# A change to a kernel

A Trainium2 kernel in raw Bass. Each change is traced through the code before it is run; then its result is given, and at the end why.

## The inputs

From the reference program:

~~~python
D_MODEL = 1024
BATCH = 1
SEQ = 128
DEPTH = 2
DEC_BATCH = 1
DEC_SEQ = 512
PAST_LEN = 128
GRID_W = 64
N_BRANCH = 4
BR_W = 512
H_A = 4
DK_A = 128
DV_A = 128
CHUNK = 64
CONV_K = 3
HY_BANDS = 16
HY_EMB = 1 + 2 * HY_BANDS
HY_FF = 64
H_C = 4
DH_C = 128
WIN_R = 8
WIN_C = 16
H_D = 4
DQK_D = 64
DV_D = 128
Q_BLOCK = 128
ROPE_BASE = 10000.0
EPS = 1e-6
N_A = 4 * BR_W + 4 * H_A
N_B = 4 * BR_W
N_C = 4 * BR_W
N_D = 4 * BR_W
N_IN = N_A + N_B + N_C + N_D
kernel_name = 'hybrid_prefix_diffusion_trunk_step'
~~~

The reference program's inputs, by name, type and shape:

~~~text
x_prompt: float32 [1, 128, 1024]
x_sample: float32 [1, 512, 1024]
state_gdn: float32 [1, 2, 2, 4, 128, 128]
cache_nat_kv: float32 [1, 2, 2, 4, 128, 128]
cache_diff_kv: float32 [1, 2, 2, 4, 128, 128]
c: float32 [1, 1024]
c_ctx: float32 [1024]
w_mod: float32 [2, 1024, 3072]
b_mod: float32 [2, 3072]
g_pre: float32 [2, 1024]
g_post: float32 [2, 1024]
w_in: float32 [2, 1024, 8208]
gdn_conv: float32 [2, 3, 1536]
gdn_a_log: float32 [2, 2, 4]
gdn_dt_bias: float32 [2, 2, 4]
gdn_norm: float32 [2, 128]
hy_conv: float32 [2, 3, 1536]
hy_w1: float32 [2, 33, 64]
hy_b1: float32 [2, 64]
hy_w2: float32 [2, 64, 64]
hy_b2: float32 [2, 64]
hy_w3: float32 [2, 64, 1024]
hy_b3: float32 [2, 1024]
hy_decay: float32 [2, 1024]
hy_skip: float32 [2, 2, 512]
nat_rpb: float32 [2, 4, 15, 31]
diff_lam: float32 [2, 4, 64]
diff_norm: float32 [2, 128]
w_branch: float32 [2, 4, 512, 1024]
w_merge: float32 [2, 1024, 4096]
b_merge: float32 [2, 4096]
w_out: float32 [2, 1024, 1024]
~~~

## The kernel

This version passes the check below. Parts that the changes do not touch are left out, as marked.

~~~python
import concourse.bass as bass
from concourse import mybir
from contextlib import ExitStack
import math
import numpy as np
DEPTH, D, NT, SAMPLE, PROMPT = 2, 1024, 640, 512, 128
HALF = NT // 2
TILES, KT, HEADS, W = 5, 8, 4, 128
GRID_W, WIN_R, WIN_C = 64, 8, 16
BANDS, HY_EMB, HY_FF = 16, 33, 64
EPS = 1e-6
LEVELS = 7
FRONT = 10
# ... lines 14 to 28 left out
def program(nc, I, O):
# ... lines 30 to 32 left out
    with ctx:
        def sb(name, shape, dt=f32):
            return ctx.enter_context(nc.sbuf_tensor(name, [shape[0], int(np.prod(shape[1:]))], dt))
# ... lines 36 to 41 left out
        h_hi, h_lo = (sb(n, [128, KT, NT], f32r) for n in ("h_hi", "h_lo"))
        h_hi_v, h_lo_v = view(h_hi, KT, NT), view(h_lo, KT, NT)
        raw_t = sb("raw", [128, MOD_RING, KT, 128])
        raw = view(raw_t, MOD_RING, KT, 128)
        w_hi_t, w_lo_t = (sb(n, [128, SPLITS, KT, 128], f32r) for n in ("w_hi", "w_lo"))
        w_hi, w_lo = view(w_hi_t, SPLITS, KT, 128), view(w_lo_t, SPLITS, KT, 128)
        y_hi_t, y_lo_t = (sb(n, [128, HEADS, NT], f32r) for n in ("y_hi", "y_lo"))
        y_hi, y_lo = view(y_hi_t, HEADS, NT), view(y_lo_t, HEADS, NT)
        merged_t = sb("merged", [128, KT, NT])
        merged = view(merged_t, KT, NT)
        tmp640 = sb("tmp640", [128, NT])
        ident, ones = sb("ident", [128, 128]), sb("ones", [128, 128])
        tri_t, strict_t = sb("tri", [128, 2, 128]), sb("strict", [128, 2, 128])
        tri, strict = view(tri_t, 2, 128), view(strict_t, 2, 128)
        level_t = sb("level", [128, 128], u8)
        level = view(level_t, 2, 64)
        blocks_t = sb("blocks", [128, 36])
        lower_16, own_16 = blocks_t[:, 0:32], blocks_t[:, 32:36]
        ident_64 = sb("ident_64", [128, 64])
        dist, w_dist = sb("dist", [128, TILES]), sb("w_dist", [128, 3])
        neg_half = sb("neg_half", [128, 16])
        tri_mid_t = sb("tri_mid", [128, 2, 128])
        tri_mid = view(tri_mid_t, 2, 128)
        fold_16 = sb("fold_16", [32, 16])
        small_t = sb("small", [128, DEPTH * HEADS, NSMALL])
        small = view(small_t, DEPTH * HEADS, NSMALL)
        vecs_t = sb("vecs", [128, DEPTH, NVEC])
        vecs = view(vecs_t, DEPTH, NVEC)
        cond_raw, cond_t = sb("cond_raw", [128, KT * 2]), sb("cond", [128, KT, 32])
        cond = view(cond_t, KT, 32)
        mods_t = sb("mod", [128, DEPTH, 24, 2])
        mods = view(mods_t, DEPTH, 24, 2)
        mod_rows_t = sb("mod_rows", [128, 2, 128])
        mod_rows = view(mod_rows_t, 2, 128)
        g_scale_t = sb("g_scale", [128, KT, 2])
        g_scale = view(g_scale_t, KT, 2)
        lam_in = sb("lam_in", [128, 256])
        lam_s = sb("lam_s", [128, 8])
        ab_w = sb("ab_w", [128, KT, 16])
        ab_both_t = sb("ab_both", [128, KT, 32], f32r)
        ab_both = view(ab_both_t, KT, 32)
        ab_s = sb("ab_s", [128, 10, 40])
        hid_t = sb("hid", [65, NT])
        hy_w12 = sb("hy_w12", [HY_FF, 2 * HY_FF])
        hid_tmp_t = sb("hid_tmp", [HY_FF, 2, NT])
        gate_sg_t = sb("gate_sg", [128, 2, NT])
        gate_sg = view(gate_sg_t, 2, NT)
# ... lines 89 to 95 stand in the diff
            def __init__(self, at=0):
                self.at = at
            def take(self, *dims):
                n = int(np.prod(dims))
# ... lines 100 to 104 left out
        M = ctx.enter_context(nc.psum_tensor("mix", [128, 2048], f32))
# ... lines 106 to 113 left out
            def at(self, layer, n):
                return layer * (self.per * self.step) + n * self.step + self.first
        def held(eng):
            eng.sem_inc(passed[eng.engine.name], 1)
# ... lines 118 to 155 left out
        A_fmm, A_fev = per_unit("A_front_mm", FRONT), per_unit("A_front_out", FRONT)
        A_rn = per_unit("A_rn")
        A_oss, A_orn = per_unit("A_oss"), per_unit("A_orn")
        A_dm, A_rest = per_unit("A_masked", 2), per_unit("A_rest")
        A_own, A_lat = per_unit("A_own_blocks", 3), per_unit("A_lat")
        A_relay = per_unit("A_relay", 6, step=16)
        A_relay_pool = per_unit("A_relay_pool", 4, step=16)
        A_q, A_qn, A_d, A_x = per_unit("A_q", 4), per_unit("A_qn", 6), per_unit("A_d", 4), per_unit("A_x", 5)
# ... lines 164 to 207 left out
        A_tmv = a.take(2 * TILES, 128)
        gate_alt = view(area, 2, NT, at=a.at - 2 * NT)
        D32, X16 = a.take(2, TILES, 32), a.take(TILES, 4, 16)
        kq = a.take(3, SP1)
        tile = lambda t: slice(CONV_TILE[t], CONV_TILE[t] + 128)
        dec = a.take(2, TILES, 128)
        decTs = [a.take(2, TILES, 128) for _ in range(2)]
# ... lines 215 to 217 left out
        XT = a.take(2, TILES, 128)
# ... lines 219 to 223 left out
        Rk, Rv, kd = (view(merged_t, 2, TILES, 128, at=i * 2 * NT) for i in range(3))
        o_tm = view(merged_t, TILES, 128, at=6 * NT)
        gram = view(gate_sg_t, TILES, 2, 128)
# ... lines 227 to 235 left out
        SP_TILES = 3
        def blocks_in(eng, t, sig):
            eng.dma_start(Z_t[8 * t:8 * t + 8, :], C16[:, t, :]).then_inc(sig.sem, sig.step)
# ... lines 239 to 243 left out
        QUARTERS = tuple((slice(32 * i, 32 * i + 32), slice(32 * (i % 2), 32 * (i % 2) + 32)) for i in range(4))
        JOIN_ORDER = (0, 1, 3, 4, 2, 6, 7, 5, 9, 8, 10, 11)
        JOIN_BRANCH = (20, 23, 25, 27)
# ... lines 247 to 253 stand in the diff
        Fi_t, Fi_p = [b_.take(2, 2, 129) for _ in range(2)], b_.take(2, 128)
        hid_eo = b_.take(4, 128)
        B_c = b_.take(3, SP1)
# ... lines 257 to 274 left out
        bias = c_.take(4, SAMPLE)
# ... lines 276 to 293 left out
        def banks(p, at=0):
# ... lines 295 to 325 left out
        def begin(eng, i):
# ... lines 327 to 329 left out
            eng.drain().then_inc(started, 1)
# ... lines 331 to 335 left out
        def _(sp):
# ... lines 337 to 345 left out
            for layer in range(DEPTH):
# ... lines 347 to 374 left out
                def relay(h):
                    sp.wait_ge(A_own.sem, A_own.at(layer, 3 * h + 2))
# ... lines 377 to 379 left out
                    sp.wait_ge(A_own.sem, A_own.at(layer, 3 * h + 3))
# ... lines 381 to 423 left out
        def _(pool):
            P = nc.gpsimd
            P.memset(neg_half[:, :], -0.5)
            held(pool)
            P.drain()
# ... lines 429 to 431 left out
            def power(layer, start_sig, n_wait, done_sig, cols, at=0):
                pool.wait_ge(start_sig.sem, start_sig.at(layer, n_wait))
                held(pool)
                P.tensor_tensor(stat[:, at:at + cols], stat[:, at:at + cols], neg_half[:, 0:cols], ALU.pow).then_inc(done_sig.sem, done_sig.step)
            def load_small(layer):
                pool.dma_start(hy_w12[0:HY_FF, :], I["w12"][layer, :, :]).then_inc(layer_in2[2].sem, layer_in2[2].step)
                pool.dma_start(feat[:, :], I["feat"]).then_inc(layer_in2[3].sem, layer_in2[3].step)
                pool.dma_start(lam_in[:, :], I["lam"][layer, :, :].to_broadcast([128, 256])).then_inc(layer_in2[0].sem, layer_in2[0].step)
                pool.dma_start(ab_w[:, :], I["ab_w"][layer, :, :]).then_inc(layer_in2[1].sem, layer_in2[1].step)
            for layer in range(DEPTH):
                if layer == 0:
                    power(layer, x_sq, 1, x_rn, 5)
                    for dst, src in ((dist, I["dist"]), (tri_t, I["tri"]), (ones, I["ones"]), (strict_t, I["strict"]), (small_t, I["small"])):
# ... lines 445 to 454 left out
                P.memset(pads, 0.0).then_inc(pad_zero.sem, pad_zero.step)
# ... lines 456 to 469 left out
                def pt(out, a_, b_):
                    return P.tensor_tensor(out, a_, b_, ALU.mult)
                def A_both(v):
                    return v.unsqueeze(1).to_broadcast([128, 2, TILES, 128])
                def A_mask(mask):
                    return mask.unsqueeze(2).to_broadcast([128, 2, TILES, 128])
                def A_head(i, h):
# ... lines 477 to 510 stand in the diff
                    pool.wait_ge(A_oss.sem, A_oss.at(layer, h + 1))
                    held(pool)
                    P.tensor_tensor(root, root, neg_half[:, 0:5], ALU.pow)
                    held(pool)
                    P.drain()
                    pt(root, root, rn_q(h)).then_inc(A_orn.sem, A_orn.step)
# ... lines 517 to 520 left out
                def A_store_done(h):
                    pool.wait_ge(A_s_out.sem, A_s_out.at(layer, h + 1))
                    held(pool)
                    P.drain().then_inc(A_stored.sem, A_stored.step)
# ... lines 525 to 527 left out
                for h in range(HEADS):
# ... lines 529 to 533 left out
                    pool.wait_ge(A_own.sem, A_own.at(layer, 3 * h + 3))
                    held(pool)
                    P.drain()
                    for t in range(SP_TILES, TILES):
# ... lines 538 to 543 stand in the diff
                    P.memset(o_tm, 0.0).then_inc(A_rest.sem, A_rest.step)
                    if h:
                        A_store_done(h - 1)
                    if h < HEADS - 1:
# ... lines 548 to 568 left out
                pool.dma_start(dec_abs, I["decay"][layer, :, :].rearrange("o (a b) -> o a b", a=4).to_broadcast([128, 4, 256])).then_inc(layer_in2[4].sem, layer_in2[4].step)
# ... lines 570 to 577 left out
                with pool.Fori(0, HEADS) as h:
                    pool.wait_ge(C["mx"].sem, C["mx"].at(layer, h * 5))
                    held(pool)
                    for r in range(SAMPLE // GRID_W):
                        e = int(r > 0)
                        at = GRID_W * (WIN_R - 2 + e - r)
                        src = I["bias"][layer, h, 64 * e:64 * e + 64, at:at + SAMPLE]
                        pool.dma_start(bias[16 * r:16 * r + 16, :, :], src.rearrange("(b i) c -> i b c", b=4)).then_inc(C["bias"].sem, C["bias"].step)
# ... lines 586 to 595 left out
                    P.drain().then_inc(C["stored"].sem, C["stored"].step)
# ... lines 597 to 618 left out
                for h in range(HEADS):
# ... lines 620 to 628 left out
                    P.drain().then_inc(Dd["stored"].sem, Dd["stored"].step)
# ... lines 630 to 654 left out
        def _(pe):
# ... lines 656 to 685 left out
            for layer in range(DEPTH):
# ... lines 687 to 820 left out
                def A_front(h, u):
# ... lines 822 to 825 left out
                    if FRONT * h + u >= 2:
                        pe.wait_ge(A_fev.sem, A_fev.at(layer, FRONT * h + u - 1))
# ... lines 828 to 849 left out
                def A_level_q(h):
                    pe.wait_ge(A_su.sem, A_su.at(layer, 5 * h))
                    if h < HEADS - 1:
                        pe.wait_ge(A_fev.sem, A_fev.at(layer, FRONT * (h + 1) + 3))
                    for d in range(2):
                        if d == 0:
                            pe.wait_ge(A_x.sem, A_x.at(layer, 5 * h + 1))
# ... lines 857 to 875 left out
                def A_mid_q(h):
                    pe.wait_ge(A_x.sem, A_x.at(layer, 5 * h + 3))
# ... lines 878 to 890 left out
                def A_last_q(h):
                    pe.wait_ge(A_x.sem, A_x.at(layer, 5 * h + 4))
# ... lines 893 to 907 left out
                def A_levels(h):
# ... lines 909 to 934 left out
                    pe.wait_ge(A_x.sem, A_x.at(layer, 5 * h + 5))
# ... lines 936 to 1177 left out
                with pe.Fori(0, HEADS) as h:
# ... lines 1179 to 1203 left out
                    for m in range(5):
# ... lines 1205 to 1213 left out
                        if m:
                            pe.wait_ge(C["pt"].sem, C["pt"].at(layer, h * 5 + m))
# ... lines 1216 to 1220 left out
                    pe.wait_ge(C["pt"].sem, C["pt"].at(layer, h * 5 + 5))
# ... lines 1222 to 1234 left out
                def D_step(i):
# ... lines 1236 to 1241 left out
                    if mixes:
                        pe.wait_ge(Dd["pt"].sem, Dd["pt"].at(layer, 9 * h + min(2 * m + 2, 9)))
# ... lines 1244 to 1382 left out
        def _(act):
# ... lines 1384 to 1388 left out
            A.drain()
# ... lines 1390 to 1399 left out
            for layer in range(DEPTH):
# ... lines 1401 to 1404 left out
                def modulated(k, src):
# ... lines 1406 to 1408 left out
                    A.activation(gate_sg[:, k % 2, 0:SAMPLE], src[:, 0:SAMPLE], ACT.Identity,
                                 scale=g_scale[:, k, 0:1], bias=mods[:, layer, k, 0:1])
                    A.activation(gate_sg[:, k % 2, SAMPLE:NT], src[:, SAMPLE:NT], ACT.Identity,
                                 scale=g_scale[:, k, 1:2], bias=mods[:, layer, k, 1:2]).then_inc(ht_raw.sem, ht_raw.step)
# ... lines 1413 to 1456 left out
                def A_hi(u):
                    split_hi(layer, base(0) + u, u)
# ... lines 1459 to 1461 left out
                def A_take(h, j):
                    to_pad(A_conv, h, j, A_block(h, j), pads[:, (3 * h + j) % 2], 1)
# ... lines 1464 to 1473 left out
                def A_front(h, u):
                    act.wait_ge(A_fmm.sem, A_fmm.at(layer, FRONT * h + u + 1))
                    src = lambda n, at=0: M[:, 512 * (u % 2) + 128 * at:512 * (u % 2) + 128 * (at + n)].rearrange("p (t c) -> p t c", c=128)
                    decT = decTs[h % 2]
                    def apart(d, t, at):
                        col = 40 * AB_NEG_MID + 20 * d + 5 * h + t
                        return A.activation(decT[:, d, t, :], src(1, at)[:, 0, :], ACT.Abs, bias=ab_s[:, col:col + 1])
                    def squares(i, sums, t, at):
                        return A.activation(A_c[:, i, tile(t)], src(1, at)[:, 0, :], ACT.Square, accum_out=sums[:, t:t + 1])
# ... lines 1483 to 1485 left out
                    elif u == 2:
                        for d in range(2):
                            apart(d, 4, d)
                        A.drain()
                        last = A.activation(decT, decT, ACT.Exp, scale=-1.0)
# ... lines 1491 to 1508 stand in the diff
                        last = copy(A_tmv[:, 5:9, :], src(4))
# ... lines 1510 to 1519 stand in the diff
                    act.wait_ge(A_relay_pool.sem, A_relay_pool.at(layer, 4 * h + 4))
                    for m in range(4):
                        last = A.activation(XY[:, 2:4, :, 16 * m:16 * m + 16], X16[:, :, 2:4, :].rearrange("p t s j -> p s t j"), ACT.Copy, scale=own_16[:, m:m + 1])
# ... lines 1523 to 1530 left out
                def A_last(h):
# ... lines 1532 to 1536 left out
                    act.wait_ge(A_x.sem, A_x.at(layer, 5 * h + 4))
                    for c in SIDES:
                        last = copy(XT[c, :, :, c], Y[c])
                    last.then_inc(A_qn.sem, A_qn.step)
                ab = lambda i: ab_s[:, 40 * i:40 * i + 40]
                def join_gate(g):
# ... lines 1543 to 1545 left out
                    elif g == 0:
                        act.wait_ge(A_dm.sem, A_dm.at(layer, 2 * HEADS))
                        act.wait_ge(A_lat.sem, A_lat.at(layer, HEADS))
                    elif g == 2:
                        act.wait_ge(A_rest.sem, A_rest.at(layer, HEADS))
                    slot = (gate_alt if g & 2 else gate_sg)[:, g % 2, :]
                    taken(A.activation(halves(slot), banks(psum_a[g % 2]), ACT.Sigmoid,
                                       bias=vecs[:, layer, V_BMERGE + g:V_BMERGE + g + 1]))
                A_take(0, 0)
                A_hi(2)
                if layer == 0:
                    lam_exp(0)
                else:
                    A_take(0, 1)
                act.wait_ge(ab_v.sem, ab_v.at(layer, 1))
                A.activation(ab(9), ab(7), ACT.Exp, scale=-1.0)
                A.activation(exp_alog[:, :], vecs[:, layer, V_ALOG:V_ALOG + 8], ACT.Exp)
                A.activation(ab(8), ab(8), ACT.Exp, scale=-1.0)
                A.drain()
                A.activation(ab(8), ab(8), ACT.Ln, bias=1.0).then_inc(ab_l.sem, ab_l.step)
                if layer:
                    A_hi(3)
                    A_silu(0)
                else:
                    A_take(0, 1)
# ... lines 1571 to 1574 left out
                if layer == 0:
                    A_hi(3)
                    A_silu(0)
                A_take(0, 2)
                for u in range(6):
                    A_front(0, u)
# ... lines 1581 to 1589 stand in the diff
                    more = h < HEADS - 1
                    if more:
                        A_take(h + 1, 0)
                        A_hi(4 * h + 6)
# ... lines 1594 to 1609 stand in the diff
                    if not more:
                        join_gate(1)
                        A_hi(19)
                    A_spread(h)
                    A_level(h)
                    if more:
                        A_take(h + 1, 2)
                        A_hi(4 * h + 8)
                        A_silu(h + 1)
                    A_mid(h)
                    A_last(h)
                    act.wait_ge(A_wt_mm.sem, A_wt_mm.at(layer, h + 1))
                    copy(Qn[:, :, 0:4, :], M[:, 0:1024].rearrange("p (d t c) -> p d t c", d=2, t=4), -1.0).then_inc(A_wt.sem, A_wt.step)
# ... lines 1623 to 1632 stand in the diff
                            join_gate(2)
                            A_hi(20)
                        if not more and n == 2:
                            sine(layer, 0)
                        if not more and n == 4:
                            join_gate(3)
                            A_hi(21)
                A.drain()
                def merge(b):
                    def pair(i, q, end):
                        n = i * 6 + (base(b) + HEADS * UNIT + 3 * q)
                        step = i * 4 + (8 * b + 2 * q)
                        for s in range(2):
                            act.wait_ge(block_done.sem, block_done.at(layer, n + s + 1))
                            act.wait_ge(merged_step.sem, merged_step.at(layer, step + s - 1))
                            taken(A.activation(halves(gate_sg[:, s, :]), banks(psum_a[s]), ACT.Sigmoid,
                                               bias=vecs[:, layer, bass.ds(i * 4 + (V_BMERGE + 8 * b + 2 * q + s), 1)]))
# ... lines 1650 to 1662 left out
                A_hi(22)
                sine(layer, 1)
                join_gate(4)
                A_hi(23)
                join_gate(5)
                A_hi(24)
                join_rows(0)
                A_hi(25)
                join_gate(6)
                A_hi(26)
                join_rows(1)
                A_hi(27)
                join_gate(7)
                A_hi(28)
                join_rows(2)
                A_hi(29)
                A_hi(30)
# ... lines 1680 to 1694 left out
                def B_gate(h):
# ... lines 1696 to 1698 left out
                    A.drain()
# ... lines 1700 to 1764 left out
                with act.Fori(0, HEADS) as h:
# ... lines 1766 to 1773 left out
                    for m in range(5):
# ... lines 1775 to 1777 left out
                        if m < 4:
                            copy(PT[:, m].rearrange("p t c -> p (t c)"), M[:, 1024:1408]).then_inc(C["pt"].sem, C["pt"].step)
                        else:
                            copy(PTp, M[:, 1536:1664]).then_inc(C["pt"].sem, C["pt"].step)
# ... lines 1782 to 1804 left out
                def D_probs(i):
                    m = i % 5
                    cols = slice(0 if m < 4 else SAMPLE, NT)
                    for j in range(2):
                        act.wait_ge(Dd["mx"].sem, Dd["mx"].at(layer, 2 * i + j + 1))
                        last = A.activation(D_p[:, i % 2, j, cols], D_scores[j][:, cols], ACT.Exp,
                                            bias=stat[:, 2 * m + j:2 * m + j + 1], accum_out=stat[:, 16 + 2 * m + j:17 + 2 * m + j])
                    last.then_inc(Dd["p"].sem, Dd["p"].step)
                def D_turned(i):
                    if i % 5 < 4:
                        act.wait_ge(Dd["first"].sem, Dd["first"].at(layer, i + 2))
                        copy(D_PT[:, 0:3, :].rearrange("p t c -> p (t c)"), M[:, NT:1024]).then_inc(Dd["pt"].sem, Dd["pt"].step)
                    t = 3 if i % 5 < 4 else 4
                    act.wait_ge(Dd["s"].sem, Dd["s"].at(layer, min(2 * i + 4, 2 * D_STEPS + 1)))
                    copy(D_PT[:, t:5, :].rearrange("p t c -> p (t c)"), M[:, 1280 + 128 * t:1920]).then_inc(Dd["pt"].sem, Dd["pt"].step)
# ... lines 1820 to 1869 left out
                def x_squares(t):
                    act.wait_ge(x_new.sem, x_new.at(layer, t + 1))
                    A.drain()
                    A.activation(tile_f32[:, t, :], x_tm[:, t, :], ACT.Square,
                                 accum_out=stat[:, X_SS + t:X_SS + t + 1]).then_inc(x_ss.sem, x_ss.step)
                def modulated_tile(t):
# ... lines 1876 to 1878 left out
                    A.drain()
                    for k in range(KT // 2 if t == 4 else KT):
                        at = 1024 * (t % 2) + 128 * k
                        last = A.activation(tile_f32[:, t, 128 * k:128 * k + 128], M[:, at:at + 128], ACT.Identity,
                                            scale=g_scale[:, k, g:g + 1], bias=mods[:, 1, k, g:g + 1])
# ... lines 1884 to 1916 left out
        def _(dve):
# ... lines 1918 to 1922 left out
            dve.drain().then_inc(cond_zero.sem, cond_zero.step)
# ... lines 1924 to 1934 left out
            def mul(out, a_, b_):
                return tt(out, a_, b_, ALU.mult)
            def add(out, a_, b_):
                return tt(out, a_, b_, ALU.add)
            def fence():
                held(dve)
                dve.drain()
# ... lines 1942 to 1962 left out
            def rms(layer, tile, sq, ss, rn, n_ss, done):
# ... lines 1964 to 1967 left out
                V.tensor_scalar(stat[:, 0:5], stat[:, 0:5], 1.0 / 128, EPS, ALU.mult, ALU.add).then_inc(ss.sem, ss.step)
                dve.wait_ge(rn.sem, rn.at(layer, n_ss))
                mul(tile, tile, per_tile(stat[:, 0:5])).then_inc(done.sem, done.step)
            for layer in range(DEPTH):
# ... lines 1972 to 1978 left out
                def lam_rest(layer):
# ... lines 1980 to 1985 left out
                    mul(lam_s[:, 5:6], lam_s[:, 5:6], vec(V_DIFF)).then_inc(lam_v.sem, lam_v.step)
# ... lines 1987 to 2018 left out
                if layer == 0:
                    dve.wait_ge(x_early.sem, 2 * x_early.step)
                    for t in range(2):
                        mul(x_n_v[:, t, :], x_tm[:, t, :], x_tm[:, t, :])
# ... lines 2023 to 2027 left out
                    V.tensor_scalar(stat[:, 0:5], stat[:, 0:5], 1.0 / D, EPS, ALU.mult, ALU.add).then_inc(x_sq.sem, x_sq.step)
# ... lines 2029 to 2061 left out
                def col(h, i, d, t):
                    at = 40 * i + 20 * d + 5 * h + t
                    return ab_s[:, at:at + 1]
                def A_lo(u):
                    split_lo(layer, base(0) + u, u)
                def A_convolve(h, j):
                    dve.wait_ge(proj_taken.sem, proj_taken.at(layer, 4 * h + j + 1))
                    convolve(A_c[:, (1, 0, 2)[j], :], h, 3 * j, A_conv, pads[:, (3 * h + j) % 2])
# ... lines 2070 to 2085 stand in the diff
                    dve.wait_ge(A_relay.sem, A_relay.at(layer, 6 * h + 3))
                    dve.wait_ge(A_relay_pool.sem, A_relay_pool.at(layer, 4 * h + 2))
                    mul(Z[:, :, 0, :], Z[:, :, 0, :], Z_beta[:, :, 0:1].to_broadcast([40, 16, 16]))
                    mul(Z[:, :, 1, :], Z[:, :, 1, :], Z_beta[:, :, 1].unsqueeze(1).to_broadcast([40, 16, 16]))
                    fence()
                    V.memset(Z_diag, -1.0)
                def A_pivots(first, end):
                    for p in range(first, end):
                        n = 15 - p
                        below = Z[:, p + 1:16, :, 0:p]
                        tmp = Z_tmp[:, 0:2 * n * p].rearrange("q (i d c) -> q i d c", i=n, d=2)
                        mul(tmp, Z[:, p + 1:16, :, p:p + 1].to_broadcast([40, n, 2, p]), Z[:, p, :, 0:p].unsqueeze(1).to_broadcast([40, n, 2, p]))
                        fence()
                        tt(below, below, tmp, ALU.subtract)
                        fence()
                def A_inverse(h):
                    V.tensor_scalar(ZO[:, :, 0:4:3, :], Z, -1.0, None, ALU.mult)
                    V.tensor_scalar(ZO[:, :, 1:3, :], Z.rearrange("p i d j -> p j d i"), -1.0, None, ALU.mult).then_inc(A_own.sem, A_own.step)
                def A_spread(h):
                    dve.wait_ge(A_relay.sem, A_relay.at(layer, 6 * h + 6))
                    dve.wait_ge(A_relay_pool.sem, A_relay_pool.at(layer, 4 * h + 4))
                    for m in range(4):
                        last = V.tensor_scalar(XY[:, 0:2, :, 16 * m:16 * m + 16], X16[:, :, 0:2, :].rearrange("p t s j -> p s t j"), own_16[:, m:m + 1], None, ALU.mult)
                    last.then_inc(A_x.sem, A_x.step)
                def A_lower(h):
                    dve.wait_ge(A_dm.sem, A_dm.at(layer, 2 * h + 1))
                    for d in range(2):
                        last = mul(dec[:, d], dec[:, d], gram[:, :, 0, :])
                    last.then_inc(A_lat.sem, A_lat.step)
                cols = lambda at, n: M[:, at:at + 5 * n].rearrange("p (t c) -> p t c", c=n)
                def update(h):
                    masks = [over(level[:, i, :].unsqueeze(1), TILES, 64) for i in range(2)]
                    for d in range(2):
                        dve.wait_ge(A_d.sem, A_d.at(layer, 4 * h + (d + 1)))
                        held(dve)
                        V.copy_predicated(X[:, d], masks[d], cols(1024 * d, 64))
                        V.copy_predicated(Y[:, d], masks[1 - d], cols(1024 * d + 512, 64)).then_inc(A_x.sem, A_x.step)
                def update_mid(h):
# ... lines 2124 to 2126 left out
                    last.then_inc(A_x.sem, A_x.step)
                def update_last(h):
                    dve.wait_ge(A_d.sem, A_d.at(layer, 4 * h + 4))
                    V.tensor_copy(XT[0:64, 0, :, 64:128], cols(1536, 64)[0:64])
                    V.tensor_copy(XT[64:128, 1, :, 0:64], cols(1536, 64)[64:128]).then_inc(A_x.sem, A_x.step)
# ... lines 2132 to 2157 left out
                def A_out_squares(h):
                    ss = stat[:, O_STAT:O_STAT + 5]
                    sq = tmp640[:, :].rearrange("p (t c) -> p t c", t=5)
                    fence()
                    mul(sq, o_tm, o_tm)
# ... lines 2163 to 2167 left out
                    V.tensor_scalar(ss, ss, 1.0 / 128, EPS, ALU.mult, ALU.add).then_inc(A_oss.sem, A_oss.step)
                def A_out_normed(h):
                    dve.wait_ge(A_orn.sem, A_orn.at(layer, h + 1))
                    mul(o_tm, o_tm, per_tile(stat[:, O_STAT:O_STAT + 5])).then_inc(A_o.sem, A_o.step)
# ... lines 2172 to 2176 left out
                A_convolve(0, 0)
                if layer == 0:
# ... lines 2179 to 2183 left out
                    for c, w in QUARTERS:
                        tt(lower_16[c], strict[c, 0, c], masks[c, of_16, 0, c], ALU.subtract)
# ... lines 2186 to 2188 left out
                ab = lambda i: ab_s[:, 40 * i:40 * i + 40]
# ... lines 2190 to 2193 left out
                A_lo(2)
                if layer:
                    A_convolve(0, 1)
                dve.wait_ge(ab_t.sem, ab_t.at(layer, 1))
                src = M[:, AB_AT:AB_AT + 80].rearrange("p (t d k h) -> p k d h t", t=5, d=2, k=2)
                for d in range(2):
                    add(dht(ab(6))[:, d], src[:, 0, d], over(vecs[:, layer, V_DT + 4 * d:V_DT + 4 * d + 4].unsqueeze(2), 4, 5))
# ... lines 2201 to 2207 left out
                V.reciprocal(ab(1), ab(9))
                V.scalar_tensor_tensor(ab(0).rearrange("p (a t) -> p a t", t=5), ab(6).rearrange("p (a t) -> p a t", t=5), -1.0,
                                               over(exp_alog[:, :].unsqueeze(2), 8, 5), ALU.mult, ALU.mult).then_inc(ab_v.sem, ab_v.step)
# ... lines 2211 to 2218 left out
                tt(ab(3), ab(7), ab(8), ALU.subtract).then_inc(ab_v.sem, ab_v.step)
                if layer == 0:
                    A_convolve(0, 1)
                dve.wait_ge(gc_e.sem, gc_e.at(layer, 1))
# ... lines 2223 to 2230 stand in the diff
                A_scaled(0)
                A_pivots(1, 4)
                for h in range(HEADS):
# ... lines 2234 to 2248 stand in the diff
                        A_out_normed(h - 1)
                    update(h)
                    if more:
                        A_lo(4 * h + 8)
                    update_mid(h)
                    if h:
                        A_out(h - 1, psum_a[(4 * h + 6 if more else 4 * HEADS + 1) % 2])
                    update_last(h)
                    if more:
# ... lines 2258 to 2270 stand in the diff
                            if n in (0, 3):
                                if n == 0:
                                    argument(0)
                                    argument_turns()
                                else:
                                    A_lo(20)
# ... lines 2277 to 2286 stand in the diff
                A_out_squares(HEADS - 1)
                A_lo(21)
                argument(1)
# ... lines 2290 to 2299 left out
                def merge(b):
                    def pair(i, q, ahead=True):
# ... lines 2302 to 2308 left out
                        for s in range(2):
# ... lines 2310 to 2320 left out
                            mul(halves(tmp640[:, :]), halves(gate_sg[:, s, :]), br)
# ... lines 2322 to 2351 left out
                def joined(j):
                    later = later_pair(layer, 0, j - 1) if j else None
                    for s in range(2):
# ... lines 2355 to 2364 left out
                        mul(halves(merged[:, 2 * j + s, :]), halves(gates), banks(M, 1024 * s)).then_inc(merged_step.sem, merged_step.step)
# ... lines 2366 to 2395 left out
                def B_windowed(h):
# ... lines 2397 to 2400 left out
                    mul(filt[:, 4, :], M[:, 1024:1280], win[:, 2, :]).then_inc(B_filt.sem, B_filt.step)
# ... lines 2402 to 2438 left out
                for h in range(HEADS):
                    more = h < HEADS - 1
# ... lines 2441 to 2472 left out
                with dve.Fori(0, HEADS) as h:
                    unit_lo(layer, 2, h, 4)
                    dve.wait_ge(C["bias"].sem, C["bias"].at(layer, h * 8 + 8))
# ... lines 2476 to 2518 left out
                def D_max(i):
                    m, turned = i % 5, 9 * ((i - 1) // 5) + 2 * ((i - 1) % 5)
                    first = 0 if m < 4 else SAMPLE
                    for j in range(2):
                        dve.wait_ge(Dd["s"].sem, Dd["s"].at(layer, 2 * i + j + 1))
                        if i and m:
                            dve.wait_ge(Dd["pt"].sem, Dd["pt"].at(layer, turned + j + 1))
                        elif i and j:
                            dve.wait_ge(Dd["pt"].sem, Dd["pt"].at(layer, turned + 1))
# ... lines 2528 to 2544 left out
                def D_norms(h):
# ... lines 2546 to 2552 left out
                    V.tensor_scalar(ss, ss, 1.0 / 128, EPS, ALU.mult, ALU.add).then_inc(Dd["ss"].sem, Dd["ss"].step)
                def D_normed(h):
                    dve.wait_ge(Dd["rn"].sem, Dd["rn"].at(layer, h + 1))
                    mul(d_os[h % 2], d_os[h % 2], per_tile(stat[:, D_STAT:D_STAT + 5])).then_inc(Dd["on"].sem, Dd["on"].step)
# ... lines 2557 to 2563 left out
                mul(gate_post, mods[:, layer, 16:24, :].rearrange("p k g -> p g k"),
                    over(vec(V_POST, 8).unsqueeze(1), 2, 8)).then_inc(gate_ready.sem, gate_ready.step)
# ... lines 2566 to 2612 left out
                def y_gated(t):
# ... lines 2614 to 2616 left out
                    mul(y_tm[:, t, 512:1024], out_tile[1][t], gate_b[:, int(t == 4), 512:1024]).then_inc(y_taken.sem, y_taken.step)
# ... lines 2618 to 2622 left out
                def x_mean(t):
                    dve.wait_ge(x_ss.sem, x_ss.at(1, t + 1))
                    ss = stat[:, X_SS + t:X_SS + t + 1]
                    V.tensor_scalar(ss, ss, 1.0 / D, EPS, ALU.mult, ALU.add).then_inc(x_sq.sem, x_sq.step)
# ... lines 2627 to 2695 left out
def layouts(x):
    f = lambda n: np.ascontiguousarray(np.asarray(x[n]))
    A = np.ascontiguousarray
# ... lines 2699 to 2734 left out
    bias = np.concatenate([half(1), half(0)], 2)
# ... lines 2736 to 2804 left out
~~~

## The check

Each version is built for the chip and then run in the instruction-level simulator with its race detector on. The run must end, and the outputs must be finite and agree with the reference within bounds. A version can fail by a data race, a semaphore race, a deadlock, NaN or inf, wrong values, a read of memory that it has not written, or a refusal by the build. The simulator fills memory that was never written with NaN and refuses most reads of bytes that still belong to an earlier tile. The race detector takes semaphore waits and drains, with what follows from them, as order. Queue order serves between TensorE's matmuls and transposes, except in the row-tile case below; on another engine it does not order a compute instruction's write after an earlier compute instruction's read, whatever the distance. It also counts as data races, when nothing orders them, two engines on one PSUM bank and 32-partition quadrant, reads included; two matmuls from different row tiles of one tiling mode into one bank and quadrant; and two Pool instructions in which different Q7 cores both read or both write the same 16 partitions, the cores being counted from each operand's start partition. A wait on an engine's compute instruction covers its earlier compute instructions. Most reads of SBUF or PSUM bytes last written under another tensor's name are refused, padding included.

## Change 1, to the kernel above

~~~diff
--- before.py
+++ after.py
@@ -89,7 +89,7 @@
         exp_alog = sb("exp_alog", [128, 8])
         gate_post_t = sb("gate_post", [128, 2, KT])
         gate_post = view(gate_post_t, 2, KT)
-        stat = sb("stat", [128, 64])
+        stat = sb("stat", [128, 80])
         AREA = 16800
         area = sb("area", [128, AREA])
         class Area:
@@ -247,7 +247,9 @@
         JOIN_AHEAD = ((21, 22), (24,), (26,), (28, 29))
         A_pairs = tuple((d, QUARTERS[2 * i + d][0], QUARTERS[2 * i + 1 - d][0], QUARTERS[d][1], QUARTERS[1 - d][1])
                         for d in range(2) for i in range(2))
-        BETA_SQ, O_STAT = 40, 56
+        BETA_SQ, BETA_RN, O_STAT, INV, SUMS = 40, 50, 60, 65, 70
+        beta_sq, beta_rn = (stat[:, at:at + 10].rearrange("p (d t) -> p d t", d=2) for at in (BETA_SQ, BETA_RN))
+        sums_k, sums_q = stat[:, SUMS:SUMS + 5], stat[:, SUMS + 5:SUMS + 10]
         rn_k, rn_q, rn_k_sq, rn_q_sq = (lambda h, i=i: stat[:, 20 * (h % 2) + 5 * i:20 * (h % 2) + 5 * i + 5] for i in range(4))
         b_ = Area(643)
         F_t, F_p = b_.take(2, 2, 192), b_.take(2, 128)
@@ -477,34 +479,36 @@
                     return ab_s[:, 40 * i:40 * i + 40].rearrange("p (d h t) -> p d h t", d=2, h=HEADS)[:, :, h, :]
                 def both(v):
                     return v.unsqueeze(1).to_broadcast([128, 2, TILES])
-                beta_sq = stat[:, BETA_SQ:BETA_SQ + 10].rearrange("p (d t) -> p d t", d=2)
                 def A_front(h):
-                    roots = stat[:, 20 * (h % 2):20 * (h % 2) + 10]
+                    roots, squares = (stat[:, 20 * (h % 2) + i:20 * (h % 2) + i + 10] for i in (0, 10))
                     pool.wait_ge(A_fev.sem, A_fev.at(layer, FRONT * h + 6))
                     held(pool)
-                    P.tensor_tensor(roots, roots, neg_half[:, 0:10], ALU.pow)
+                    P.tensor_tensor(roots, stat[:, SUMS:SUMS + 10], neg_half[:, 0:10], ALU.pow)
                     held(pool)
                     P.drain()
-                    pt(stat[:, 20 * (h % 2) + 10:20 * (h % 2) + 20], roots, roots)
+                    pt(squares, roots, roots)
+                    pt(beta_rn, A_head(1, h), both(rn_k(h)))
                     held(pool)
                     P.drain()
-                    pt(beta_sq, A_head(1, h), both(rn_k_sq(h)))
-                    pt(A_head(5, h), A_head(5, h), both(rn_k_sq(h)))
+                    pt(A_head(5, h), A_head(5, h), both(rn_k_sq(h))).then_inc(A_rn.sem, A_rn.step)
+                    if h == 0:
+                        P.memset(XT, 0.0)
+                    pool.wait_ge(A_own.sem, A_own.at(layer, 3 * h + 2))
+                    held(pool)
+                    for t in range(SP_TILES, TILES):
+                        blocks_in(pool, t, A_relay_pool)
+                    if h == HEADS - 1:
+                        A_masked(h)
+                def A_masked(h):
+                    decT = decTs[h % 2]
+                    if h == HEADS - 1:
+                        pool.wait_ge(A_lat.sem, A_lat.at(layer, h + 1))
+                    else:
+                        pool.wait_ge(A_x.sem, A_x.at(layer, 5 * h + 2))
+                    held(pool)
+                    pt(decT, decT, A_mask(tri))
                     held(pool)
                     P.drain()
-                    pt(A_head(1, h), A_head(1, h), both(rn_k(h))).then_inc(A_rn.sem, A_rn.step)
-                    if h == 0:
-                        P.memset(XT, 0.0)
-                    decT = decTs[h % 2]
-                    pool.wait_ge(A_own.sem, A_own.at(layer, 3 * h + 1))
-                    held(pool)
-                    pt(dec, decT, beta_sq.unsqueeze(3).to_broadcast([128, 2, TILES, 128])).then_inc(A_dm.sem, A_dm.step)
-                    pt(decT, decT, A_mask(tri))
-                    pool.wait_ge(A_own.sem, A_own.at(layer, 3 * h + 2))
-                    held(pool)
-                    P.drain()
-                    for t in range(SP_TILES, TILES):
-                        blocks_in(pool, t, A_relay_pool)
                     pt(decT, decT, A_both(gram[:, :, 1, :])).then_inc(A_dm.sem, A_dm.step)
                 def A_o_root(h):
                     root = stat[:, O_STAT:O_STAT + 5]
@@ -538,6 +542,8 @@
                         inverses_back(pool, t, A_relay_pool)
                     if h:
                         A_o_root(h - 1)
+                    if h < HEADS - 1:
+                        A_masked(h)
                     if h:
                         pool.wait_ge(A_ot.sem, A_ot.at(layer, h))
                         held(pool)
@@ -1491,18 +1497,18 @@
                     elif u == 3:
                         copy(A_tmv[:, 0:4, :], src(4))
                         for t in range(4):
-                            last = squares(0, rn_k(h), t, t)
+                            last = squares(0, sums_k, t, t)
                     elif u == 4:
                         for t in range(4):
-                            last = squares(1, rn_q(h), t, t)
+                            last = squares(1, sums_q, t, t)
                     elif u == 5:
                         copy(A_tmv[:, 4:5, :], src(1))
-                        squares(0, rn_k(h), 4, 0)
-                        squares(1, rn_q(h), 4, 1)
+                        squares(0, sums_k, 4, 0)
+                        squares(1, sums_q, 4, 1)
                         copy(gram[:, 4, :, :], src(2, 2))
                         A.drain()
-                        A.activation(rn_k(h), rn_k(h), ACT.Copy, bias=EPS)
-                        last = A.activation(rn_q(h), rn_q(h), ACT.Copy, bias=128.0 * EPS, scale=128.0)
+                        A.activation(sums_k, sums_k, ACT.Copy, bias=EPS)
+                        last = A.activation(sums_q, sums_q, ACT.Copy, bias=128.0 * EPS, scale=128.0)
                     elif u < 8:
                         last = copy(gram[:, 2 * (u - 6):2 * (u - 6) + 2, :, :].rearrange("p t j c -> p (t j) c"), src(4))
                     elif u == 8:
@@ -1510,10 +1516,22 @@
                     else:
                         last = copy(A_tmv[:, 9:10, :], src(1))
                     last.then_inc(A_fev.sem, A_fev.step)
-                def A_keys(h, out, i, d, x0=0):
+                def A_keys(h, out, i, d):
                     for t in range(TILES):
                         at = 40 * i + 20 * d + 5 * h + t
-                        A.activation(out[:, d, t, :], A_tmv[:, x0 + t, :], ACT.Identity, scale=ab_s[:, at:at + 1])
+                        A.activation(out[:, d, t, :], A_tmv[:, t, :], ACT.Identity, scale=ab_s[:, at:at + 1])
+                def A_values(h):
+                    for d in range(2):
+                        for t in range(TILES):
+                            A.activation(Rv[:, d, t, :], A_tmv[:, TILES + t, :], ACT.Identity, scale=beta_rn[:, d, t:t + 1])
+                def A_gram_rows(h, d):
+                    if d == 0:
+                        act.wait_ge(A_own.sem, A_own.at(layer, 3 * h + 1))
+                        A.drain()
+                    for t in range(TILES):
+                        last = A.activation(dec[:, d, t, :], gram[:, t, 0, :], ACT.Identity, scale=beta_sq[:, d, t:t + 1])
+                    if d:
+                        last.then_inc(A_dm.sem, A_dm.step)
                 cols = lambda at, n: M[:, at:at + 5 * n].rearrange("p (t c) -> p t c", c=n)
                 def A_spread(h):
                     act.wait_ge(A_relay.sem, A_relay.at(layer, 6 * h + 6))
@@ -1581,9 +1599,11 @@
                 A_hi(4)
                 for u in (6, 7):
                     A_front(0, u)
+                A_gram_rows(0, 0)
+                A_gram_rows(0, 1)
+                A_hi(5)
                 A_silu_v(0)
                 A_gate(0)
-                A_hi(5)
                 for u in (8, 9):
                     A_front(0, u)
                 for h in range(HEADS):
@@ -1594,16 +1614,14 @@
                         for u in range(3):
                             A_front(h + 1, u)
                         A_hi(4 * h + 7)
+                        A_take(h + 1, 1)
                     else:
                         join_gate(0)
                         A_hi(18)
                     act.wait_ge(A_rn.sem, A_rn.at(layer, h + 1))
                     for d in range(2):
                         A_keys(h, Rk, 5, d)
-                    for d in range(2):
-                        A_keys(h, Rv, 1, d, TILES)
-                    if more:
-                        A_take(h + 1, 1)
+                    A_values(h)
                     act.wait_ge(A_sb.sem, A_sb.at(layer, 5 * h))
                     for d in range(2):
                         A_keys(h, kd, 3, d)
@@ -1623,10 +1641,15 @@
                     if more:
                         A_silu_v(h + 1)
                         A_gate(h + 1)
-                        A_hi(4 * h + 9)
                     for n, units in enumerate(((), (3, 4, 5), (6, 7), (8,), (9,))):
+                        if more and n == 2:
+                            A_hi(4 * h + 9)
+                        if more and n == 3:
+                            A_gram_rows(h + 1, 1)
                         for u in units if more else ():
                             A_front(h + 1, u)
+                        if more and n == 2:
+                            A_gram_rows(h + 1, 0)
                         act.wait_ge(A_va.sem, A_va.at(layer, 5 * h + n + 1))
                         copy(vn, M[:, 1024:1280].rearrange("p (d c) -> p d c", d=2)).then_inc(A_vn.sem, A_vn.step)
                         if not more and n == 1:
@@ -2070,16 +2093,21 @@
                 def A_decays(h):
                     dve.wait_ge(A_fev.sem, A_fev.at(layer, FRONT * h + 3))
                     for c, w in QUARTERS:
-                        last = mul(D32[c], decTs[h % 2][c, :, :, c], lower_16[c].unsqueeze(1).unsqueeze(1).to_broadcast([32, 2, TILES, 32]))
-                    last.then_inc(A_own.sem, A_own.step)
+                        mul(D32[c], decTs[h % 2][c, :, :, c], lower_16[c].unsqueeze(1).unsqueeze(1).to_broadcast([32, 2, TILES, 32]))
+                def A_factor(h):
+                    dve.wait_ge(A_fev.sem, A_fev.at(layer, FRONT * h + 6))
+                    fence()
+                    V.reciprocal(stat[:, INV:INV + 5], sums_k)
+                    fence()
+                    mul(beta_sq, ab_s[:, 40:80].rearrange("p (d h t) -> p d h t", d=2, h=HEADS)[:, :, h, :],
+                        stat[:, INV:INV + 5].unsqueeze(1).to_broadcast([128, 2, TILES])).then_inc(A_own.sem, A_own.step)
                 def A_blocks(h):
                     dve.wait_ge(A_fev.sem, A_fev.at(layer, FRONT * h + 8))
-                    dve.wait_ge(A_rn.sem, A_rn.at(layer, h + 1))
                     fence()
                     for c, w in QUARTERS:
                         mul(D32[c], D32[c], gram[c, :, 0, c].unsqueeze(1).to_broadcast([32, 2, TILES, 32]))
                     V.tensor_copy(C16[:, :, 32:34].rearrange("p t d -> p d t"),
-                                  stat[:, BETA_SQ:BETA_SQ + 10].rearrange("p (d t) -> p d t", d=2))
+                                  beta_sq)
                     fence()
                     add(C16[:, :, 0:32].rearrange("p t (d j) -> p d t j", d=2), D32[:, :, :, 0:16], D32[:, :, :, 16:32]).then_inc(A_own.sem, A_own.step)
                 def A_scaled(h):
@@ -2223,8 +2251,9 @@
                 mul(ab(5), ab(1), ab(2)).then_inc(ab_done.sem, ab_done.step)
                 A_lo(3)
                 A_convolve(0, 2)
+                A_decays(0)
+                A_factor(0)
                 A_lo(4)
-                A_decays(0)
                 A_blocks(0)
                 A_lower(0)
                 A_lo(5)
@@ -2234,15 +2263,14 @@
                     more = h < HEADS - 1
                     if more:
                         A_lo(4 * h + 6)
-                    A_pivots(4, 9)
+                    A_pivots(4, 15)
+                    A_inverse(h)
                     A_lo(4 * h + 7 if more else 18)
-                    A_pivots(9, 15)
-                    A_inverse(h)
-                    if more:
-                        A_convolve(h + 1, 0)
                     if h:
                         A_out_squares(h - 1)
                     A_spread(h)
+                    if more:
+                        A_convolve(h + 1, 0)
                     if more:
                         A_convolve(h + 1, 1)
                     if h:
@@ -2258,13 +2286,9 @@
                         A_convolve(h + 1, 2)
                     if h:
                         split_y(h - 1, A_y, False)
-                    if more:
-                        A_lo(4 * h + 9)
-                    else:
+                    if not more:
                         A_lo(19)
                     dve.wait_ge(A_rest.sem, A_rest.at(layer, h + 1))
-                    if more:
-                        A_decays(h + 1)
                     for n in range(5):
                         A_step(h, n)
                         if not more:
@@ -2277,10 +2301,14 @@
                             elif n == 1:
                                 argument_rest()
                             continue
-                        if n == 1:
+                        if n == 0:
+                            A_decays(h + 1)
+                            A_factor(h + 1)
+                        elif n == 1:
                             A_blocks(h + 1)
                         elif n == 2:
                             A_lower(h + 1)
+                            A_lo(4 * h + 9)
                         elif n == 3:
                             A_scaled(h + 1)
                             A_pivots(1, 4)
~~~

### Trace

1. Hunks in the diff's order.
- `stat` grows from 64 to 80 columns.
- New layout: `BETA_SQ` 40..49, `BETA_RN` 50..59, `O_STAT` 60..64, `INV` 65..69, `SUMS` 70..79.
- Pool `A_front`: roots now come from `SUMS`, `beta_rn` is new, the products into `beta_sq`, `A_head(1, h)` and `dec` are gone, and the masking of `decT` moves to `A_masked`.
- Pool head loop: `A_masked(h)` is added for h < 3.
- ACT `A_front`: squares go to `sums_k` and `sums_q`.
- ACT: `A_values` and `A_gram_rows` are new. The latter writes `dec` and increments `A_dm`.
- ACT order: `A_hi` and `A_take` calls move.
- DVE: `A_decays` loses its increment, `A_factor` gains it, and `A_blocks` loses its `A_rn` wait.
- DVE order: `A_decays`, `A_factor`, `A_lo`, `A_convolve` and the pivots move.

2. Space and ranges. is followed by the growth: 16 fp32, 64 bytes per partition. Head parity uses columns 0..39 and the five new ranges end at 79, with no overlap. The values of `X_SS` and `D_STAT` are in left-out lines.

3. Sums. ACT writes `sums_k[:, t]` through `accum_out` for t = 0..4, drains, then adds EPS in place. `A_fev` 10h+6 covers both Copy activations. Is the single buffer overwritten too early? Head 1's first square is in unit 3, at n=1 of head 0. ACT has by then waited `A_rn` at 1, incremented after Pool's pow that reads `SUMS`. DVE's `reciprocal` of head 0 precedes `A_own` 1, for which `A_gram_rows(0, 0)` waited. Both reads are ordered.

4. `A_factor`. `V.reciprocal` writes INV, `fence()` follows, then `mul(beta_sq, ab(1) of head h, INV)`. Its value is beta/(sum+EPS), the old beta times `rn_k_sq`. `ab(1)` was written by `V.reciprocal(ab(1), ab(9))`, with fences since, and Pool no longer changes it. The operands are fp32 in SBUF with [128, 2, 5] views. For head 1 the rewrite of `beta_sq` follows `A_lower(0)`'s wait on `A_dm` 1, so ACT has finished reading head 0's copy.

5. `beta_rn`. Pool computes roots, drains, and writes `squares` and `beta_rn` from them. It drains again and increments `A_rn` on the `A_head(5, h)` product. ACT waits `A_rn` at h+1 before `A_values`. The scale beta times `rn_k` equals the old `A_head(1, h)` product, so Rv keeps its value. Rewriting for head h+1 waits `A_fev` 10(h+1)+6, issued on ACT after `A_values(h)`.

6. `A_own` counts. Head 0: `A_factor` 1, `A_blocks` 2, `A_inverse` 3. Head 3: 10, 11, 12. The waits 3h+1, 3h+2 and 3h+3 still match, and `C16` takes `beta_sq` on DVE itself, so losing the `A_rn` wait is covered by a fence.

7. `A_dm` now has two incrementing engines. Can `A_lower` be passed by the wrong one? Head 0: ACT gives 1. Pool's `A_masked(0)` waits `A_x` 2, which comes from `update(0)` on DVE after `A_lower(0)`. Head 3: ACT gives 7 and Pool has given three. `A_masked(3)` waits `A_lat` 4, which `A_lower(3)` raises. The value 2h+1 is therefore exact. PE does not wait on `A_dm`; it waits on `A_rest` h+1, which Pool raises after `A_masked(h)`.

8. Does the new Pool wait close a cycle? At head h Pool has already done `inverses_back` and `A_o_root(h-1)`. DVE reaches `update(h)` through `A_spread` (inverses back) and `A_out_normed(h-1)` (root done). PE's `A_level_q` wants `A_fev` 10(h+1)+3, and ACT runs those three units at the start of head h. Nothing printed there needs `A_rest` h+1. No cycle appears. In head 3 `A_masked` sits at the end of `A_front`, before `join_gate(0)`'s wait for `A_dm` 8.

9. Contents of `dec`. The old path was Pool `pt(dec, decT, beta_sq)`, then DVE `mul(dec[:, d], dec[:, d], gram[:, :, 0, :])`. The result was decT · beta/|k|² · (k·k'), the decayed key gram with beta. In the new path ACT writes `dec[:, d, t, :]` from `gram[:, t, 0, :]` with scale `beta_sq[:, d, t:t + 1]`, so `dec` is gram · beta/|k|². The decay remains to be multiplied in. Does `A_lower` do that?

10. `A_lower` stands in the printed kernel between `A_spread` and `update`, and no hunk touches it. Its line is still `last = mul(dec[:, d], dec[:, d], gram[:, :, 0, :])`. For head 0, d=0 this leaves gram² · beta/|k|². The d index reaches only `beta_sq`, so both directions lose the difference in their decays. `decTs` enters `dec` nowhere: its printed readers after ACT's in-place Exp are `A_decays` (the 16-blocks) and `A_masked` (the query side).

11. Does a later line restore it? `dec` feeds the levels that join the 16-wide inverses, and the masks there, `level`, select blocks by `copy_predicated` only. The diagonal 16-blocks from `D32` keep the true decay, so the merged inverse mixes two different matrices. The postponement of `A_masked` until `A_x` or `A_lat` guards an unmasked `decT` that `A_lower` does not read. The error is of the size of the term itself, because the gram is of unnormalised keys and the exponential decay is absent.

12. Could this become inf first? The 16-to-128 joins are a few products, and the head output is normed by root mean square. Growth over four tiles could be large, but nothing printed forces overflow in fp32. Finite wrong values are likelier.

13. Remaining orders. `A_gram_rows(1, 0)` follows units 6 and 7, and its drain covers the `gram` copies on ACT. Its overwrite of head 0's `dec` at n=2 comes after the `A_wt_mm` wait and the `A_va` waits, past PE's level products. Gram of head h+1 over `A_masked(h)`'s read leans on PE waits in left-out lines. `A_take(h + 1, 1)` moved earlier on ACT, and DVE's convolutions keep the order 0, 1, 2.

14. Weighing. The counts and hand-offs that can be read hold. The remaining doubts are the left-out PE waits. The certain fault, on every schedule, is `A_lower` multiplying by the gram a second time in place of the decay. The forecast is a run that ends with finite outputs away from the reference.

Verdict before the run: it gives wrong values (chance of passing: 4 in 100).

### Result

The version produced NaN or inf.

~~~text
NonfiniteError: mix has 11910 nonfinite elements, 36.346435546875%
~~~

## Trying a fix

Step 10 found the fault: `A_lower` multiplies `dec` by the gram again instead of by `decT`. The 11910 nonfinite elements of `mix`, 36.346435546875%, are likely that undecayed squared gram growing through the joins, the overflow that step 12 thought less likely.

~~~diff
--- before.py
+++ after.py
@@ -2139,5 +2139,5 @@
                     dve.wait_ge(A_dm.sem, A_dm.at(layer, 2 * h + 1))
                     for d in range(2):
-                        last = mul(dec[:, d], dec[:, d], gram[:, :, 0, :])
+                        last = mul(dec[:, d], dec[:, d], decTs[h % 2][:, d])
                     last.then_inc(A_lat.sem, A_lat.step)
                 cols = lambda at, n: M[:, at:at + 5 * n].rearrange("p (t c) -> p t c", c=n)
~~~

The product becomes gram times beta over the squared norm times decay, the former value of `dec`. `decTs[h % 2][:, d]` has the same 128 by 5 by 128 shape. ACT's exponential precedes the `A_dm` increment that `A_lower` awaits, and `A_masked` changes `decT` only after `A_x` 5h+2 or `A_lat` 4, both after this read. No count or space changes. The remaining risk is a race in left-out PE waits that the NaN hid. Chance of passing: 87 in 100.

The patched version passed the check.

The pass confirms that the wrong factor in `A_lower`, the gram in place of the decay, was the whole fault this check could see, and that no race lay behind the NaN in the simulator; the patched version was not run on a chip. It does not show where the first inf arose. The patch cures the fault, adds no wait and gives up no part of the change. The try's word on left-out PE waits was a guess, marked as a risk.

## Why change 1 failed

The deciding rule is the code's own algebra: a product split between two engines needs each factor exactly once. Before the change, Pool supplied `decT` and `beta_sq` and `A_lower` supplied the gram, so the line in `A_lower` was right. Once `A_gram_rows` supplies the gram, the factor left for `A_lower` is `decT`. The wrong product is plain arithmetic, so a chip would compute a wrong `dec` too (not run).

The trace in hindsight. Steps 9 to 11 reached the cause. Step 12 preferred finite wrong values because the joins are "a few products" and the head output is normed. The joins were not counted: eight 16-wide blocks in a 128-wide tile allow chains of up to seven `dec` factors, before four tiles of state. The norm cannot keep earlier values finite, since `A_out_squares` reads `o_tm`, downstream of those products, and squares it.

The printed code does not show the size of k·k', so overflow was probable, not provable; NaN or inf deserved to stand beside wrong values. Step 11 called the error "of the size of the term itself", but a surplus unnormalised k·k' can make it far larger.

Step 11 also noted that the late `A_masked` guards a tile that `A_lower` does not read, and drew nothing from it. That guard hinted at the intended operand, though it also keeps Pool's `A_dm` increment behind `A_lower`'s wait: in the patched version `A_lower` reads `decTs` before Pool masks it, ordered by `A_lat` or `A_x`.

To carry over. When a product's factors are moved between engines, write out the full product before and after, including the untouched consumer. If a surplus unnormalised factor enters a matrix inverse or recurrence, count how often it multiplies itself before choosing finite wrong values over overflow, and credit a norm only with what follows it.
